# A change to a kernel

A Trainium2 kernel in Tile. Each change is traced through the code before it is run; then its result is given, and at the end why.

## The inputs

From the reference program:

~~~python
D_MODEL = 1024
BATCH = 1
SEQ = 512
DEPTH = 1
D_MIX = 2 * D_MODEL
D_CONV = D_MIX // 2
D_LRU = D_MIX - D_CONV
CONV_GROUPS = 8
LRU_HEADS = 8
LRU_HEAD_DIM = D_LRU // LRU_HEADS
CONV_KERNEL = 31
SHORT_CONV = 4
LRU_C = 8.0
D_IN = 3 * D_CONV + 2 * D_LRU
EPS = 1e-6
N_META = 16
GRID_W = 64
Q_BLOCK = 128
ROPE_THETA = 10000.0
MLA_HEADS = 4
Q_LORA = 256
KV_LORA = 128
NOPE_DIM = 128
ROPE_DIM = 64
V_DIM = 128
QK_DIM = NOPE_DIM + ROPE_DIM
GQA_HEADS = 4
GQA_KV_HEADS = 2
GQA_DIM = 128
AXIAL_HALF = GQA_DIM // 2
MLA_WIDTH = MLA_HEADS * V_DIM
GQA_WIDTH = GQA_HEADS * GQA_DIM
MIX_WIDTH = MLA_WIDTH + GQA_WIDTH
IN_SPLITS = (Q_LORA, KV_LORA, ROPE_DIM, GQA_HEADS * GQA_DIM, GQA_KV_HEADS * GQA_DIM, GQA_KV_HEADS * GQA_DIM)
IN_COLS = sum(IN_SPLITS)
IN_OFFSETS = tuple(int(o) for o in np.cumsum(IN_SPLITS)[:-1])
N_EXPERTS = 32
TOP_K = 4
D_FF = D_MODEL
SWIGLU_LIMIT = 7.0
SWIGLU_ALPHA = 1.702
RMS_EPS = 1e-6
LN_EPS = 1e-5
DEEPNORM_ALPHA = (2.0 * DEPTH) ** 0.25
def setup_inputs(seed=0):
    out = dict(first_inputs(seed))
    for name, value in second_inputs(seed + 1).items():
        if name != "x":
            out[name + "_2"] = value
    return out
def setup_inputs(seed=0):
    import zlib
    import numpy as np
    out = dict(_drawn_inputs(seed))
    spreads = {}
    factors = {'dw_b': 4.444,
     'cln_b': 6.888,
     'pw2_b': 3.803,
     'br': 8.0,
     'bi': 4.67,
     'g_q_a_2': 4.67,
     'g_q_gqa_2': 5.606,
     'g_k_gqa_2': 5.089,
     'b_router_2': 3.538,
     'b_gate_up_2': 8.0,
     'b_down_2': 6.41,
     'ln2_b_2': 2.853}
    for name, (base, spread) in spreads.items():
        noise = np.random.default_rng([zlib.crc32(name.encode()), seed]).standard_normal(out[name].shape)
        drawn = base * np.exp(spread * noise) if base else spread * noise
        out[name] = __import__('jax').numpy.asarray(drawn.astype(out[name].dtype))
    for name, factor in factors.items():
        out[name] = (out[name] * factor).astype(out[name].dtype)
    return out
~~~

## The kernel

This version passes the check below. Parts that the changes do not touch are left out, as marked.

~~~python
from contextlib import ExitStack
import numpy as np
import concourse.bass as bass
import concourse.tile as tile
from concourse import mybir
from concourse._compat import with_exitstack
F32 = mybir.dt.float32
F32R = mybir.dt.float32r
BF16 = mybir.dt.bfloat16
I32 = mybir.dt.int32
AF = mybir.ActivationFunctionType
OP = mybir.AluOpType
PSUM = bass.MemoryType.PSUM
DRAM = bass.MemoryType.DRAM
D = 1024
S = 512
NM = 16
NK = S + NM
HK = NK // 2
# ... lines 20 to 29 left out
def _tables():
    f = np.float32
    inv = (f(10000.0) ** (-np.arange(0, 64, 2, dtype=f) / f(64))).astype(f)
    pos = np.concatenate([np.arange(NM, NK), np.arange(NM)]).astype(f)
# ... lines 34 to 47 left out
    sq = np.zeros((128, 5, 128), f)
    sq[:, 0] = np.eye(128, dtype=f)
    sq[p, 1, swap] = 1.0
    sq[:, 2] = (p[:, None] < p[None, :])
    sq[:, 3] = p[None, :] + f(BIG)
    sq[:, 4, 0] = p
    sq[:, 4, 1:33] = np.arange(32)[None, :]
    sq[:, 4, 33:65] = (p[:, None] % 32 == np.arange(32)[None, :])
    sq[:, 4, 65] = p % 32
    return {"t_rope": np.ascontiguousarray(rope.astype(f)), "t_sq": sq}
class Weights:
    def __init__(self, nc, pools, slots):
        self.nc, self.slots = nc, list(slots)
        self.parts = [(pools, f"wpart{i}") for i in range(2)]
        self.todo, self.raw, self.part = [], [], []
    def add(self, *loads, split=True, n=2048):
        self.todo.append((loads, split, n))
    def issue(self):
        if not self.todo:
            return
        loads, split, n = self.todo.pop(0)
        pool, tag = slot = self.slots.pop(0)
        t = pool.tile([128, 2048], F32, tag=tag, name="wraw", bufs=1)
        for view, src in loads:
            self.nc.sync.dma_start(out=view(t), in_=src)
        self.raw.append((t, split, n, slot))
# ... lines 74 to 76 left out
    def split(self):
        t, s, n, slot = self.raw.pop(0)
        if not s:
            self.part.append((t, slot))
            return
        self.slots.append(slot)
        pool, tag = slot = self.parts.pop(0)
        self.parts.append(slot)
        hi = pool.tile([128, 2048], F32R, tag=tag + "h", name="whi", bufs=1)
        lo = pool.tile([128, 2048], F32R, tag=tag + "l", name="wlo", bufs=1)
        self.nc.scalar.copy(out=hi[:, :n], in_=t[:, :n])
        self.nc.vector.tensor_tensor(out=lo[:, :n], in0=t[:, :n], in1=hi[:, :n].bitcast(F32), op=OP.subtract)
        self.part.append((hi, lo))
        self.issue()
    def release(self, slot):
        self.slots.append(slot)
        self.issue()
    def ahead(self, n):
        while len(self.part) < n and self.raw:
            self.split()
    def get(self, ahead=1):
        self.ahead(1 + ahead)
        return self.part.pop(0)
@with_exitstack
def block_kernel(ctx, tc, A, out, dbg=None, upto=99):
# ... lines 102 to 110 left out
    wp = ctx.enter_context(tc.tile_pool(name="wp", bufs=3))
    msch = ctx.enter_context(ExitStack())
    msch.enter_context(tc.manual_schedule())
    def psa(name="pa", shape=(128, 512)):
        return ps.tile(list(shape), F32, tag="a", name=name, bufs=4)
    def pss(name="pss"):
        return ps.tile([128, 2, 512], F32, tag="s", name=name, bufs=2)
# ... lines 118 to 122 left out
    def split(pl, src, shape, tag, bufs=None, hi_engine=None):
        hi = pl.tile(shape, F32R, tag=tag + "h", name=tag + "h", bufs=bufs)
        lo = pl.tile(shape, F32R, tag=tag + "l", name=tag + "l", bufs=bufs)
        split_to(hi, lo, src)
        return hi, lo
    def split_to(hi, lo, src):
        act.copy(out=hi, in_=src)
        dve.tensor_tensor(out=lo, in0=src, in1=hi.bitcast(F32), op=OP.subtract)
    def bcast(v, pl, tag, bufs=None):
# ... lines 132 to 135 left out
    W = Weights(nc, wp, [(wp, f"wraw{i}") for i in range(RAW)])
# ... lines 137 to 145 left out
    for c in range(8):
        W.add(*[(lambda t, q_=q_: k8(t)[:, :, 128 * q_:128 * q_ + 128],
                 w_in[:, 1024 * q_ + 128 * c:1024 * q_ + 128 * c + 128].rearrange("(k p) n -> p k n", p=128))
                for q_ in range(2)])
    def add_gates(i):
        W.add(*[(lambda t, q_=q_: t[:, 256 * q_:256 * q_ + 256].rearrange("p (h e) -> p h e", h=2),
                 A[w][0, 2 * i:2 * i + 2].rearrange("h p e -> p h e")) for q_, w in enumerate(("wr", "wi"))], split=False)
# ... lines 153 to 156 left out
    for i in range(4):
        add_cols(w_in, 4096 + 256 * i)
        W.add((kn(2, 1024), mod_w[256 * i:256 * i + 256, 2048:3072].rearrange("(k p) n -> p k n", p=128)), split=False)
# ... lines 160 to 177 left out
    for hf in range(2):
        for g in (1, 0):
            W.add((kn(4, 512), w_o[512 * g:512 * g + 512, 512 * hf:512 * hf + 512]
                   .rearrange("(k p) n -> p k n", p=128)))
    b_gu, b_dn = A["b_gate_up_2"][0], A["b_down_2"][0]
    for src, n in ((b_gu, 2 * D), (b_dn, D)):
        W.add(*[(lambda t, q_=q_, n=n: t[32 * q_:32 * q_ + 32, 0:n], src) for q_ in range(2)], split=False)
    w_gu, w_dn = A["w_gate_up_2"][0], A["w_down_2"][0]
    NI = NE + NXS
    G, DN = [(0, q_) for q_ in range(4)] + [(1, q_) for q_ in range(4)], [(2, q_) for q_ in range(4)]
# ... lines 188 to 190 left out
    def add_pass(n, of):
        for e, g, q_ in passes(n):
            gu, dn = of(e)
            w = dn if g == 2 else gu[:, 1024 * g:1024 * g + 1024]
            W.add((kn(2, 1024), w[256 * q_:256 * q_ + 256, :].rearrange("(k p) n -> p k n", p=128)))
# ... lines 196 to 198 left out
    pB = st.enter_context(tc.tile_pool(name="pB", bufs=1))
# ... lines 200 to 215 left out
    ident = sq5[:, 0, :]
    def row_load(i, r0, src):
        pool.dma_start(out=R[r0:r0 + src.shape[0], i, :], in_=src)
# ... lines 219 to 241 left out
    act.activation(out=ss[:, 4:8], in_=ss[:, 0:4], func=AF.Sqrt, scale=1.0 / D, bias=eps[:, 0:1])
    dve.reciprocal(out=ss[:, 8:12], in_=ss[:, 4:8])
    C = const.tile([128, 4, 128], F32, name="C")
    def columns(i):
        pt = psa("ptr")
        pe.transpose(pt[:, 0:128], R[:, i, :], ident)
        act.copy(out=C[:, i, :], in_=pt[:, 0:128])
# ... lines 249 to 252 left out
    g_q_a, g_kv_a, g_q_g, g_k_g = col(8, 2, 3), col(10, 1, 3), col(11, 1, 3), col(12, 1, 3)
# ... lines 254 to 257 left out
    V = const.tile([128, 12, 8], F32, name="V")
    ca, sA, sB, cvec, ncvec = V[:, 0], V[:, 1], V[:, 2], V[:, 3], V[:, 4]
    ptc = psa("ptc")
    pe.transpose(ptc[:, 0:8], Rc, ident[0:8, 0:8])
# ... lines 262 to 273 left out
    for k in range(8):
        pt = psa("ptx")
        for i in range(4):
            pe.transpose(pt[:, 128 * i:128 * i + 128], xt[i][:, 128 * k:128 * k + 128], ident)
        act.copy(out=nT[:, k, :], in_=pt)
# ... lines 279 to 281 left out
    pm = psa("pm")
    for hf in range(2):
        mod_add(7, 1024 * hf, 1024 * hf + 1024)
        for m in range(8 * hf, 8 * hf + 8):
# ... lines 286 to 289 left out
    hh = pB.tile([128, 8, S], F32R, tag="hh", name="hh")
    hl = pB.tile([128, 8, S], F32R, tag="hl", name="hl")
    for k in range(8):
        if k % 2:
            act.activation(out=nT[:, k, :], in_=nT[:, k, :], func=AF.Identity, scale=sA[:, k:k + 1], bias=sB[:, k:k + 1])
# ... lines 295 to 297 left out
        split_to(hh[:, k, :], hl[:, k, :], nT[:, k, :])
        if k == 2:
            W.ahead(1)
    for k in range(8):
        dump(f"hT{k}", nT[:, k, :])
    pX.close()
    stY = ExitStack()
    pY = stY.enter_context(tc.tile_pool(name="pY", bufs=1, side="right"))
    pA = stA.enter_context(tc.tile_pool(name="pA", bufs=1))
    z, t_, q, po, tm = V[:, 5], V[:, 6], V[:, 7], V[:, 8], V[:, 9]
    dve.tensor_scalar(out=tm, in0=lam, scalar1=-1.0, scalar2=None, op0=OP.mult)
    dve.tensor_tensor(out=z, in0=lam, in1=tm, op=OP.min)
    act.activation(out=z, in_=z, func=AF.Exp)
    dve.tensor_scalar(out=po, in0=z, scalar1=2.0, scalar2=None, op0=OP.add)
    dve.reciprocal(out=po, in_=po)
    dve.tensor_tensor(out=t_, in0=z, in1=po, op=OP.mult)
    dve.tensor_tensor(out=q, in0=t_, in1=t_, op=OP.mult)
    dve.tensor_scalar(out=po, in0=q, scalar1=1.0 / 17, scalar2=1.0 / 15, op0=OP.mult, op1=OP.add)
    for n in (13, 11, 9, 7, 5, 3, 1):
        dve.tensor_tensor(out=po, in0=po, in1=q, op=OP.mult)
        dve.tensor_scalar(out=po, in0=po, scalar1=1.0 / n, scalar2=None, op0=OP.add)
    dve.tensor_tensor(out=po, in0=po, in1=t_, op=OP.mult)
    dve.tensor_scalar(out=tm, in0=tm, scalar1=0.0, scalar2=None, op0=OP.max)
    dve.scalar_tensor_tensor(out=tm, in0=po, scalar=2.0, in1=tm, op0=OP.mult, op1=OP.add)
    dve.tensor_scalar(out=cvec, in0=tm, scalar1=-LRU_C, scalar2=None, op0=OP.mult)
    dve.tensor_scalar(out=ncvec, in0=tm, scalar1=LRU_C, scalar2=None, op0=OP.mult)
    bg = []
    def drain(n):
        for _ in range(min(n, len(bg))):
            bg.pop(0)()
    def proj(o, w, m, xs, nk, n):
        (wh, wl) = w
        wv = [t[:, :nk * n].rearrange("p (k n) -> p k n", k=nk) for t in (wh, wl)]
        for k in range(nk):
            mm3(o, [t[:, k, 128 * m:128 * m + 128] for t in wv], [t[:, k, :] for t in xs], k == 0, k == nk - 1)
    acc = pY.tile([128, 8, NK], F32, tag="acc", name="acc")[:, :, 0:S]
# ... lines 334 to 339 stand in the diff
        return ylru[:, c, :]
    VV = 13
    def vv(name):
        return pA.tile([128, S + 32], F32, tag="vv", name=name, bufs=VV)
    vt = {}
    def conv31(c):
        v, st_ = vt[c], {}
        def start():
            st_["o"] = acc[:, c, :] if c in POOL_CONV else pss("pc")[:, 0, :]
            act.activation(out=st_["o"], in_=v[:, 30:30 + S], func=AF.Identity, scale=dw_col(30, c),
# ... lines 350 to 356 stand in the diff
            dve.scalar_tensor_tensor(out=acc[:, c, :] if j == 29 else st_["o"], in0=v[:, j:j + S], scalar=dw_col(j, c),
                                     in1=st_["o"], op0=OP.mult, op1=OP.add)
        if c in POOL_CONV:
            start()
            for j in range(30):
                tap(j)
        else:
            bg.append(start)
            bg.extend((lambda j=j: tap(j)) for j in range(30))
    for c in range(8):
        w = W.get(1)
        pcv, pcg = psa("pcv"), psa("pcg")
        proj(pcv, w, 0, (hh, hl), 8, 256)
        proj(pcg, w, 1, (hh, hl), 8, 256)
        sg = pA.tile([128, S], F32, tag="sg", name="sg", bufs=2)
        act.activation(out=sg, in_=pcg, func=AF.Sigmoid)
        drain(DR_V)
        v = vt[c] = vv("v")
        dve.memset(v[:, 0:30], 0.0)
        dve.tensor_tensor(out=v[:, 30:30 + S], in0=pcv, in1=sg, op=OP.mult)
        conv31(c)
    for c in range(8):
        dump(f"v{c}", vt[c][:, 30:30 + S])
    xs_, xsp, ixs = {}, {}, {}
    lxb = pA.tile([128, 2, S + 4], F32, tag="lx", name="lx")
    def lru_in(p):
        wx = W.get(1)
        for m in range(2):
            c = 2 * p + m
            plx = psa("plx")
# ... lines 387 to 393 stand in the diff
            for j in range(3):
# ... lines 395 to 401 stand in the diff
        g = pB.tile([128, 2, 512], F32R, tag="hm", name="gw")
        split_to(g[:, 0, :], g[:, 1, :], t[:, 0:512])
        W.release(slot)
        W.ahead(1)
        gw.append((g[:, 0, :], g[:, 1, :]))
    def lru_gates(p):
        wri = gw.pop(0)
        for c in (2 * p, 2 * p + 1):
            pr, pi = psa("pr"), psa("pi")
            mm3(pr, [t[:, 128 * (c % 2):128 * (c % 2) + 128] for t in wri], xsp[c], True, True)
            mm3(pi, [t[:, 256 + 128 * (c % 2):384 + 128 * (c % 2)] for t in wri], xsp[c], True, True)
            ix = ixs[c] = vv("ixs")[:, 0:S]
            act.activation(out=r8[:, c, :], in_=pr, func=AF.Sigmoid, bias=br[:, c:c + 1])
            act.activation(out=ix, in_=pi, func=AF.Sigmoid, bias=bi[:, c:c + 1])
            drain(DR_G)
            dve.tensor_tensor(out=ix, in0=ix, in1=xs_[c], op=OP.mult)
    t2 = {}
    def lru_a(cs):
        for c in cs:
            t2[c] = vv("t2")[:, 0:S]
            act.activation(out=t2[c], in_=r8[:, c, :], func=AF.Tanh, scale=ncvec[:, c:c + 1])
            act.activation(out=r8[:, c, :], in_=r8[:, c, :], func=AF.Exp, scale=cvec[:, c:c + 1])
            sqa = pA.tile([128, S], F32, tag="sg", name="sqa", bufs=2)
            act.activation(out=sqa, in_=r8[:, c, :], func=AF.Square)
            dve.scalar_tensor_tensor(out=t2[c], in0=sqa, scalar=1.0, in1=t2[c], op0=OP.add, op1=OP.mult)
    def lru_b(cs):
        for c in cs:
            act.activation(out=t2[c], in_=t2[c], func=AF.Sqrt)
        for c in cs:
            dve.tensor_tensor(out=ixs[c], in0=ixs[c], in1=t2[c], op=OP.mult)
            dve.tensor_tensor_scan(out=t2[c], data0=r8[:, c, :], data1=ixs[c], initial=0.0, op0=OP.mult, op1=OP.add)
# ... lines 433 to 435 left out
    def gate_acc(i):
        wg, slot = W.get(0)
# ... lines 438 to 443 left out
        W.release(slot)
        W.ahead(1)
    def silu_proj(dst, i, mid=None, beside=None):
        w = W.get(1)
        for m in range(2):
# ... lines 449 to 451 left out
            p_ = psa("pcs")
            proj(p_, w, m, (hh, hl), 8, 256)
# ... lines 454 to 461 left out
    gacc = pA.tile([128, 2, S + 4], F32, tag="lx", name="gacc").rearrange("p a b -> p (a b)")[:, 0:D]
# ... lines 463 to 470 left out
    pmu = pss("pmu")[:, 0, :]
# ... lines 472 to 479 left out
    W.ahead(3)
    pst_ = pss("pvar")[:, 0, :]
# ... lines 482 to 488 left out
    act.activation(out=cst[:, 1, :], in_=cst[:, 0, :], func=AF.Sqrt, scale=1.0 / D, bias=eps[:, 0:1])
# ... lines 490 to 492 left out
    prs = pss("prs")[:, 0, :]
    def normal(c):
        dve.tensor_tensor(out=acc[:, c, :], in0=acc[:, c, :], in1=prs, op=OP.mult)
        act.activation(out=acc[:, c, :], in_=acc[:, c, :], func=AF.Silu, scale=ncg[:, c:c + 1], bias=cln_b[:, c:c + 1])
    def chs(c):
        split_to(ch[:, c, :], cl[:, c, :], acc[:, c, :])
    def spread(m):
        if m == 0:
            for i in range(4):
                pe.matmul(prs[:, 128 * i:128 * i + 128], cst[:, 1, i:i + 1].to_broadcast([128, 128]), ident,
# ... lines 503 to 506 left out
    ch = pB.tile([128, 8, S], F32R, tag="hh", name="ch")
    cl = pB.tile([128, 8, S], F32R, tag="hl", name="cl")
# ... lines 509 to 515 left out
    yc = pY.tile([128, 8, NK], F32, tag="acc", name="yc")[:, :, 0:S]
    def yparts(u):
        ys = []
        for n in (2 * u, 2 * u + 1):
            src = yc[:, n, :] if n < 8 else ylru[:, n - 8, :]
            ys.append([pA.tile([128, S + 32], F32R, tag="vv", name="yb", bufs=VV)[:, 0:S] for _ in range(2)])
            split_to(*ys[-1], src)
        return ys
    for i in range(4):
        w = W.get(1)
        pps = [psa("pp"), psa("pp")]
        wv = [t.rearrange("p (k n) -> p k n", k=8) for t in w]
        for k in range(8):
            for m in range(2):
                mm3(pps[m], [t[:, k, 128 * m:128 * m + 128] for t in wv], [t[:, k, :] for t in (ch, cl)], k == 0, k == 7)
# ... lines 531 to 538 left out
            lru_y(range(4, 8))
    ys = yparts(0)
    for c in range(8):
        dump(f"yc{c}", yc[:, c, :])
        dump(f"ylru{c}", ylru[:, c, :])
    vec = pA.tile([128, 4, D], F32, tag="r8", name="vec")
    gb, fin, leg, leb = [vec[:, i, :] for i in range(4)]
    for t, v in ((gb, A["mod_b"][0, 2048:3072]), (fin, A["final_g"]), (leg, A["ln_emb_g_2"]), (leb, A["ln_emb_b_2"])):
        pool.dma_start(out=t, in_=bass.AP(tensor=v.tensor, offset=v.offset, ap=[[0, 128], [1, D]]))
    for hf in range(2):
        pg = pss("pg")[:, 0, :]
        pe.matmul(pg, ones, gacc[:, 512 * hf:512 * hf + 512], start=True, stop=True)
        dve.scalar_tensor_tensor(out=gb[:, 512 * hf:512 * hf + 512], in0=pg, scalar=1.0,
                                 in1=gb[:, 512 * hf:512 * hf + 512], op0=OP.add, op1=OP.add)
    pO = pA
    x2 = pB.tile([128, 4, D], F32, tag="hl", name="x2")
    pool.dma_start(out=x2, in_=x_in.rearrange("(i p) d -> p i d", p=128))
    def ln_stats(pl, src, n, dst, e):
        bs = pl.tile([128, 2, 6], F32, tag="bs", name="bs", bufs=2)
        for q_ in range(2):
            dve.bn_stats(out=bs[:n, q_, :], in_=src[:, 512 * q_:512 * q_ + 512])
        mv = pl.tile([128, 2], F32, tag="mv", name="mv", bufs=2)
        dve.bn_aggr(out=mv[:n], in_=bs[:n])
        act.activation(out=dst[:, 0:1], in_=mv[:n, 1:2], func=AF.Sqrt, bias=eps[:n, e:e + 1])
        dve.reciprocal(out=dst[:, 0:1], in_=dst[:, 0:1])
        dve.scalar_tensor_tensor(out=dst[:, 1:2], in0=mv[:n, 0:1], scalar=-1.0, in1=dst[:, 0:1],
                                 op0=OP.mult, op1=OP.mult)
    def affine(t, n, g, b):
        dve.tensor_tensor(out=t, in0=t, in1=g[:n], op=OP.mult)
        dve.tensor_tensor(out=t, in0=t, in1=b[:n], op=OP.add)
    hm = pB.tile([NM, D], F32, tag="hm", name="hm")
# ... lines 570 to 585 stand in the diff
        ys[u + 1] = yparts(u + 1)
        if u == 4:
            ys[6] = yparts(6)
        for i in range(4):
            out_mm(u, w, ys[u], i)
        if u == 2:
# ... lines 592 to 599 stand in the diff
    hT = [pY.tile([128, 8, NK], F32R, tag=t, name=n) for t, n in (("acc", "hTh"), ("ylru", "hTl"))]
    def emb(i):
        hi_, t = h[:, i, :], ss[:, 16 + 8 * i:24 + 8 * i]
# ... lines 603 to 616 stand in the diff
        act.activation(out=t[:, 5:6], in_=t[:, 5:6], func=AF.Sqrt, bias=eps[:, 1:2])
# ... lines 618 to 643 stand in the diff
    split_to(hT[0][:, :, S:], hT[1][:, :, S:], pt[:, 0:128].rearrange("p (k n) -> p k n", k=8))
    stA.close()
    st1 = ExitStack()
    p1 = st1.enter_context(tc.tile_pool(name="p1", bufs=1))
    pG = st1.enter_context(tc.tile_pool(name="pG", bufs=1))
    scr = pB.tile([128, 8, S], F32, tag="hl", name="scr").rearrange("p a b -> p (a b)")
# ... lines 650 to 663 stand in the diff
        free.extend(ts)
    permr = const.tile([128, 128], F32R, name="permr")
    act.copy(out=permr, in_=sq5[:, 1, :])
    def wide(p):
        return p[:, :, 0:HK]
    def w2(t):
        return t.rearrange("p (a n) -> p a n", a=2)
    def zproj(w, n, cols, meta):
# ... lines 672 to 682 stand in the diff
        return o
    def cslice(c0):
        return lambda t: t[:, c0:c0 + 128]
    stat = const.tile([128, 2, 40], F32, name="stat")
    pool.memset(stat, 1.0)
    sums = psa("sums")
    def colsum(c0, sq, ntile):
        for i in range(ntile):
            m = 128 if i < 4 else NM
            pe.matmul(sums[0:m, 8 * i + c0:8 * i + c0 + 1], sq[:, 128 * i:128 * i + m], ones[:, 0:1],
                      start=True, stop=True)
    def swapped(parts, n):
        if n == S:
            o = psa("psw")
            pe.matmul(o, permr, parts[0], start=True, stop=False)
            pe.matmul(o, permr, parts[1], start=False, stop=True)
            return o
        o = pss("psw")
        for q_ in range(2):
            sl_ = slice(HK * q_, HK * q_ + HK)
            pe.matmul(o[:, q_, 0:HK], permr, parts[0][:, sl_], start=True, stop=False)
            pe.matmul(o[:, q_, 0:HK], permr, parts[1][:, sl_], start=False, stop=True)
        return wide(o)
    def shp(ap, n):
        return ap[:, 0:S] if n == S else w2(ap[:, 0:NK])
    def cosines(zc, n, tab):
        pool.tensor_tensor(out=zc[:, 0:n], in0=zc[:, 0:n], in1=rope[:, 2 * tab, 0:n], op=OP.mult)
    def rotate(zc, parts, n, tab):
        sw = swapped(parts, n)
        t1 = take()
        dve.tensor_tensor(out=shp(t1, n), in0=sw, in1=shp(rope[:, 2 * tab + 1, :], n), op=OP.mult)
        dve.tensor_tensor(out=zc[:, 0:n], in0=zc[:, 0:n], in1=t1[:, 0:n], op=OP.add)
        give(t1)
    def normed(zc, c0):
        o = pss("pbc")
        for i in range(5):
            m = 128 if i < 4 else NM
            f0 = 128 * i
            while f0 < 128 * i + m:
                f1 = min(128 * i + m, HK if f0 < HK else NK)
                q_ = f0 // HK
                pe.matmul(o[:, q_, f0 - HK * q_:f1 - HK * q_],
                          stat[0:m, 1, 8 * i + c0:8 * i + c0 + 1].to_broadcast([m, 128]),
                          ident[0:m, f0 - 128 * i:f1 - 128 * i], start=True, stop=True)
                f0 = f1
        dve.tensor_tensor(out=w2(zc[:, 0:NK]), in0=w2(zc[:, 0:NK]), in1=wide(o), op=OP.mult)
    def stat_rsqrt(c0):
        for lo_, hi_, m in ((0, 4, 128), (4, 5, NM)):
            src, d0, d1 = [t.rearrange("p (i c) -> p i c", c=8)[:, :, c0:c0 + 1] for t in
                           (sums[0:m, 8 * lo_:8 * hi_], stat[0:m, 0, 8 * lo_:8 * hi_], stat[0:m, 1, 8 * lo_:8 * hi_])]
            act.activation(out=d0, in_=src, func=AF.Sqrt, bias=eps[0:m, 0:1])
            dve.reciprocal(out=d1, in_=d0)
    def taken(src, n, gain, scale):
        t = take()
        act.activation(out=shp(t, n), in_=src, func=AF.Copy, scale=gain)
        if scale is None:
            return t
        sq = take()
        act.activation(out=shp(sq, n), in_=src, func=AF.Square, scale=scale)
        return t, sq
    R128 = 128.0 ** -0.5
    QC = 64
    kgp, qgp, qa, kr, kvn, wz = [None] * 2, [None] * 4, [None] * 2, [None], [None], [None]
    def unit(m):
        if m == 0:
            wz[0] = W.get(1)
        return wz[0]
    vg = [pG.tile([128, 5, 256], F32R, tag=t, name=t) for t in ("vgh", "vgl")]
# ... lines 751 to 763 stand in the diff
        colsum(1 + g, sq, 5)
        give(sq)
        stat_rsqrt(1 + g)
        rotate(t, kp, NK, 1)
        yield
        normed(t, 1 + g)
# ... lines 770 to 776 stand in the diff
        stat_rsqrt(0)
        yield
        normed(t, 0)
# ... lines 780 to 786 stand in the diff
        rotate(t, kr[0], NK, 0)
        split_to(kr[0][0], kr[0][1], t)
        give(t)
    def g_qa(m):
        t, sq = taken(zproj(unit(m), 256, cslice(128 * m), False), S, g_q_a[:, m:m + 1], 1.0 / 16)
        qa[m] = split(p1, t[:, 0:S], [128, S], f"qa{m}")
        give(t)
        yield
        colsum(QC + m, sq, 4)
        give(sq)
    def g_qg(hd):
        t, sq = taken(zproj(unit(hd % 2), 256, cslice(128 * (hd % 2)), False), S, g_q_g, R128)
        qp = qgp[hd] = split(pG, t[:, 0:S], [128, S], f"qg{hd}")
        cosines(t, S, 1)
        yield
        colsum(QC + 2 + hd, sq, 4)
        give(sq)
        rotate(t, qp, S, 1)
        split_to(qp[0], qp[1], t[:, 0:S])
        give(t)
    def staggered(gens):
        live = []
        while gens or live:
            if gens:
                live.insert(0, gens.pop(0))
            live = [g for g in live if next(g, live) is not live]
    qr, qn_, kn_, vm = [None] * 2, [None] * 4, [None] * 4, [None] * 2
    def g_qr(pair):
        pq = psa("pqr")
        for k in range(2):
            mm3(pq, [t[:, k, 512 + 128 * pair:640 + 128 * pair] for t in wqv], qa[k], k == 0, k == 1)
        t = taken(pq, S, 1.0, None)
        qp = qr[pair] = split(p1, t[:, 0:S], [128, S], f"qr{pair}")
        cosines(t, S, 0)
        yield
        rotate(t, qp, S, 0)
        split_to(qp[0], qp[1], t[:, 0:S])
        give(t)
    def latent_values(pair, ks=range(5)):
# ... lines 826 to 828 left out
        for i in ks:
            m = 128 if i < 4 else NM
            pv = psa("pvm")
# ... lines 832 to 834 left out
            split_to(vm[pair][0][0:m, i, :], vm[pair][1][0:m, i, :], o_)
    def latent_head(hd):
        pq = psa("pqn")
        for k in range(2):
            mm3(pq, [t[:, k, 128 * hd:128 * hd + 128] for t in wqv], qa[k], k == 0, k == 1)
        qn_[hd] = split(pG, pq, [128, S], f"qg{hd}")
        pk = pss("pkn")
        for q_ in range(2):
            mm3(pk[:, q_, 0:HK], [t[:, 256 * hd:256 * hd + 128] for t in wkv],
                [t[:, HK * q_:HK * q_ + HK] for t in kvn[0]], True, True)
        kn_[hd] = [pG.tile([128, NK], F32R, tag=f"kgp{hd % 2}{t}", name="kn") for t in "hl"]
        act.copy(out=w2(kn_[hd][0]), in_=wide(pk))
        dve.tensor_tensor(out=w2(kn_[hd][1]), in0=wide(pk), in1=w2(kn_[hd][0]).bitcast(F32), op=OP.subtract)
    P = {}
    def scores(hd, i):
        if hd >= 4:
            parts, sc = [(qgp[hd - 4], kgp[(hd - 4) // 2], 0, 128)], hd - 2
        else:
            b0 = 64 * (hd % 2)
            parts, sc = [(qn_[hd], kn_[hd], 0, 128), (qr[hd // 2], kr[0], b0, b0 + 64)], 1
        s_ = pss("psc")
        for q_ in range(2):
            kk = slice(HK * q_, HK * q_ + HK)
            for n, (qp, kp, p0_, p1_) in enumerate(parts):
                mm3(s_[:, q_, 0:HK], [t[p0_:p1_, 128 * i:128 * i + 128] for t in qp],
                    [t[p0_:p1_, kk] for t in kp], n == 0, n == len(parts) - 1)
        mx = const.tile([128, 4], F32, tag="mx", name="mx", bufs=4)
        pp = p1.tile([128, NK], F32, tag="P", name="P", bufs=8)
        dve.tensor_reduce(out=mx[:, 0:1], in_=wide(s_), axis=mybir.AxisListType.XY, op=OP.max)
        dve.tensor_scalar(out=mx[:, 1:2], in0=mx[:, 0:1], scalar1=qsn[:, i, sc:sc + 1], scalar2=None, op0=OP.mult)
        act.activation(out=w2(pp), in_=wide(s_), func=AF.Exp, scale=qst[:, i, sc:sc + 1], bias=mx[:, 1:2],
# ... lines 866 to 873 left out
    def probs_T(hd, kt):
        m = 128 if kt < 4 else NM
        pt = psa("ptp")
        for i in range(4):
            pe.transpose(pt[0:m, 128 * i:128 * i + 128], P[hd, i][:, 128 * kt:128 * kt + m], ident)
        hi, lo = PT[kt] = [pPs[0].tile([128, S], F32R, tag=t, name=t, bufs=3)[0:m] for t in ("PTh", "PTl")]
        act.copy(out=hi, in_=pt[0:m])
        return lambda: dve.tensor_tensor(out=lo, in0=pt[0:m], in1=hi.bitcast(F32), op=OP.subtract)
    o2 = pB.tile([128, 2, S], F32, tag="hm", name="o2")
    po_ = {}
    def values(hd, kt):
        m = 128 if kt < 4 else NM
        v, c0 = (vg, 128 * ((hd - 4) // 2)) if hd >= 4 else (vm[hd // 2], 128 * (hd % 2))
        if kt == 0:
            po_[hd] = psa("pov")
        mm3(po_[hd], [t[0:m, kt, c0:c0 + 128] for t in v], PT.pop(kt), kt == 0, kt == 4)
    osp = []
    def weighed(hd):
        g = hd // 4
        if not osp:
            osp.extend(pB.tile([128, 8, S], F32R, tag=t, name=n) for t, n in (("hl", "osh"), ("hh", "osl")))
        act.activation(out=osp[0][:, hd, :], in_=po_[hd], func=AF.Copy, scale=g_o[:, hd:hd + 1])
        dve.scalar_tensor_tensor(out=osp[1][:, hd, :], in0=po_[hd], scalar=g_o[:, hd:hd + 1],
                                 in1=osp[0][:, hd, :].bitcast(F32), op0=OP.mult, op1=OP.subtract)
        sq = o2[:, g, :] if hd % 4 == 0 else pPs[0].tile([128, S], F32, tag="osq", name="osq", bufs=2)
        act.activation(out=sq, in_=po_[hd], func=AF.Square, scale=512.0 ** -0.5)
        if hd % 4:
            pool.tensor_tensor(out=o2[:, g, :], in0=o2[:, g, :], in1=sq, op=OP.add)
    qst = const.tile([128, 4, 8], F32, name="qst")
    qsn = const.tile([128, 4, 8], F32, name="qsn")
    def g_scales():
        act.copy(out=qst[:, :, 0:6], in_=sums[:, QC:QC + 32].rearrange("p (i c) -> p i c", c=8)[:, :, 0:6])
        dve.tensor_tensor(out=qst[:, :, 1:2], in0=qst[:, :, 0:1], in1=qst[:, :, 1:2], op=OP.add)
        act.activation(out=qst[:, :, 1:6], in_=qst[:, :, 1:6], func=AF.Sqrt, bias=eps[:, 0:1])
        dve.reciprocal(out=qst[:, :, 1:6], in_=qst[:, :, 1:6])
        dve.tensor_scalar(out=qst[:, :, 1:2], in0=qst[:, :, 1:2], scalar1=192.0 ** -0.5, scalar2=None, op0=OP.mult)
        dve.tensor_scalar(out=qst[:, :, 2:6], in0=qst[:, :, 2:6], scalar1=R128, scalar2=None, op0=OP.mult)
        dve.tensor_scalar(out=qsn[:, :, 1:6], in0=qst[:, :, 1:6], scalar1=-1.0, scalar2=None, op0=OP.mult)
        yield
    def g_scores(i):
        scores(heads[0], i)
        yield
        divide()
    wqv, wkv, qrs, pPs = [], [], [g_qr(0), g_qr(1)], []
    def g_first(pair):
        if pair == 0:
            wqv.extend(t[:, 0:1536].rearrange("p (k n) -> p k n", k=2) for t in W.get(1))
            wkv.extend(t[:, 0:1024] for t in W.get(0))
            stY.close()
            pPs.append(st1.enter_context(tc.tile_pool(name="pP", bufs=1, side="right")))
        next(qrs[pair])
        yield
    def g_values(ks):
# ... lines 927 to 933 stand in the diff
    beside = {2: [(latent_head, 0)], 3: [(latent_head, 1)], 4: [(latent_head, 2)],
              5: [(latent_head, 3), (latent_values, 1)]}
    for s_, hd in enumerate(heads):
        for kt in range(5):
            if s_ == 7 and late:
                divide()
            rest = probs_T(hd, kt)
            if kt < 4 and s_ < 7:
                scores(heads[s_ + 1], kt)
            if len(late) > (kt < 4):
                divide()
            rest()
            if s_ == 0 and kt in (1, 2):
                next(qrs[kt - 1], None)
            if kt == 0 and s_:
                values(heads[s_ - 1], 4)
            if kt == 1 and s_:
                weighed(heads[s_ - 1])
            if kt:
                values(hd, kt - 1)
        for f, *a in beside.get(s_, []):
            f(*a)
        if s_ > 5:
            W.ahead(s_ - 5)
    values(heads[7], 4)
    weighed(heads[7])
    rst = const.tile([128, 4, 2], F32, name="rst")
    def o_scales():
        pso = psa("pso")
        for g in range(2):
# ... lines 964 to 966 left out
        act.activation(out=rst, in_=pso[:, 0:8].rearrange("p (i g) -> p i g", i=4), func=AF.Sqrt, bias=eps[:, 0:1])
# ... lines 968 to 983 left out
    W.parts.insert(0, (pK, "wpart2"))
    bgu = pK.tile([64, 2 * D], F32R, tag="bgu", name="bgu")
    bdn = pK.tile([64, D], F32R, tag="bdn", name="bdn")
    def biases(dst, n):
        bt, slot = W.get(0)
# ... lines 989 to 996 left out
        W.release(slot)
# ... lines 998 to 1010 left out
    def norm1(i):
        hi_ = hr[:, i, :]
        st_ = ss[:, 40 + 2 * i:42 + 2 * i]
        ln_stats(pC, hi_, 128, st_, 1)
        act.activation(out=hi_, in_=hi_, func=AF.Identity, scale=st_[:, 0:1], bias=st_[:, 1:2])
        affine(hi_, 128, l1g, l1b)
        pool.dma_start(out=h1_d[128 * i:128 * i + 128, :], in_=hi_)
    def logits(i):
        hi_ = hr[:, i, :]
        pt = pss("pth1")
        for k in range(8):
            pe.transpose(pt[:, k // 4, 128 * (k % 4):128 * (k % 4) + 128], hi_[:, 128 * k:128 * k + 128], ident)
        hT1 = pC.tile([128, 8, 128], F32, tag="hT1", name="hT1", bufs=2)
        act.copy(out=hT1, in_=pt.rearrange("p a (k n) -> p (a k) n", k=4))
        pl_ = psa("plog")
# ... lines 1026 to 1028 left out
        h2 = pB.tile([128, D], F32, tag="hm", name="h2")
        act.activation(out=h2, in_=hi_, func=AF.Copy, scale=ALPHA)
        pool.dma_start(out=acc_d[128 * i:128 * i + 128, :], in_=h2)
    for hf in range(2):
        sl_ = slice(512 * hf, 512 * hf + 512)
        wb = [t.rearrange("p (k n) -> p k n", k=4) for t in W.get(1)]
        wa = [t.rearrange("p (k n) -> p k n", k=4) for t in W.get(1)]
        for i in range(4):
            pa, pb = psa("pwa"), psa("pwb")
# ... lines 1038 to 1040 left out
            if hf == 0 and i == 0:
                o_scales()
            t1 = pC.tile([128, 512], F32, tag="t1", name="t1", bufs=3)
            act.activation(out=t1, in_=pa, func=AF.Copy, scale=rst[:, i, 0:1])
            dve.scalar_tensor_tensor(out=t1, in0=pb, scalar=rst[:, i, 1:2], in1=t1, op0=OP.mult, op1=OP.add)
            dve.scalar_tensor_tensor(out=hr[:, i, sl_], in0=hr[:, i, sl_], scalar=ALPHA, in1=t1, op0=OP.mult, op1=OP.add)
            if hf:
# ... lines 1048 to 1067 left out
    pp_ = psa("ppos")
# ... lines 1069 to 1073 left out
    for i in range(4):
        act.activation(out=ex[:, i, :], in_=lg[:, i, 0:NE], func=AF.Exp, bias=nmx[:, i:i + 1])
# ... lines 1076 to 1093 left out
    def rows_at(oh, cols):
        pi_ = psa("pidx")
# ... lines 1096 to 1170 left out
    def transposed(xg, a):
        pt = psa("pxt")
        for k in range(4):
            pe.transpose(pt[:, 128 * k:128 * k + 128], xg[:, 512 * a + 128 * k:512 * a + 128 * k + 128], ident)
        return slice(4 * a, 4 * a + 4), pt.rearrange("p (k n) -> p k n", k=4)
    def swiglu(pg, ac):
# ... lines 1177 to 1179 left out
        act.activation(out=sg, in_=v2[:, :, :, 0], func=AF.Sigmoid, scale=1.702)
# ... lines 1181 to 1187 left out
    def act_T(ac, c):
        pt = psa("pat")
        for j in range(2):
            pe.transpose(pt[:, 128 * j:128 * j + 128], ac[:, 256 * c + 128 * j:256 * c + 128 * j + 128], ident)
        return slice(2 * c, 2 * c + 2), pt[:, 0:256].rearrange("p (k n) -> p k n", k=2)
    def into(parts, k, src):
        split_to(*[t[:, k, :] for t in parts], src)
    W.slots += [(pM, f"wraw{RAW + i}") for i in range(RAWX)]
    W.parts.append((pM, "wpart3"))
# ... lines 1197 to 1223 left out
    def xpose(n):
        it = its[n]
        it["pt"] = [transposed(it["xg"], a) for a in range(2)]
    def xparts(n):
        it = its[n]
        it["xp"] = [pM.tile([128, 8, 128], F32R, tag=t, name=t, bufs=2) for t in ("xTh", "xTl")]
        for pt in it["pt"]:
            into(it["xp"], *pt)
# ... lines 1232 to 1235 left out
            it["at"] = [pM.tile([128, 8, 128], F32R, tag=t, name=t) for t in ("ath", "atl")]
# ... lines 1237 to 1242 left out
    def finish(n):
        it = its.pop(n)
        y = pM.tile([128, D], F32, tag="y", name="y")
        act.activation(out=y.rearrange("p (a n) -> p a n", a=2), in_=it["acc"][2], func=AF.Copy, scale=it["gt"])
# ... lines 1247 to 1255 left out
    before = {0: [], 1: [(at_parts, -1, 2), (at_parts, -1, 3)], 2: [(place, 2)], 4: [(finish, -1), (gather, 2)],
              5: [(xparts, 1)], 6: [(glu, 0, 0)], 9: [(at_parts, 0, 0), (at_parts, 0, 1)], 10: [(glu, 0, 1)]}
# ... lines 1258 to 1268 left out
    for n in range(NI + 1):
# ... lines 1270 to 1280 left out
        for p, (e, g, q_) in zip(where, passes(n)):
            run(before.get(p, []), n)
            it = its[e]
            wh, wl = [t.rearrange("p (k n) -> p k n", k=2) for t in W.get(AHEAD - 1)]
            if q_ == 0:
                bias = bgu[:, 1024 * g:1024 * g + 1024] if g < 2 else bdn
                acc = pss("pg")
                it.setdefault("acc", {})[g] = acc
                for c in range(2):
                    pe.matmul(acc[:, c, :], it["se"], bias[:, 512 * c:512 * c + 512], start=True, stop=False)
            acc, src = it["acc"][g], it["xp"] if g < 2 else it["at"]
            for k in range(2):
                sh, sl_ = [t[:, 2 * q_ + k, :] for t in src]
                last = q_ == 3 and k == 1
# ... lines 1295 to 1297 left out
                if k == 0:
                    run(midst.get(p, []), n)
            W.ahead(AHEAD)
# ... lines 1301 to 1303 left out
    with tc.For_i(NXS, total, 1) as it:
        with tc.manual_schedule():
# ... lines 1306 to 1328 left out
            for g, (w, bias, src) in enumerate(((gu[:, 0:D], bguf[:, 0:D], xT), (gu[:, D:], bguf[:, D:], xT),
                                                (dn, bdnf, aT))):
                p_ = pss("pg")
                for c in range(2):
                    pe.matmul(p_[:, c, :], se, bias[:, 512 * c:512 * c + 512], start=True, stop=False)
                for q_ in range(4):
# ... lines 1335 to 1337 left out
                    sp.dma_start(out=t, in_=w[256 * q_:256 * q_ + 256, :].rearrange("(k p) n -> p k n", p=128))
                    for k in range(2):
                        for c in range(2):
                            pe.matmul(p_[:, c, :], src[:, 2 * q_ + k, :], t[:, k, 512 * c:512 * c + 512],
                                      start=False, stop=(q_ == 3 and k == 1))
# ... lines 1343 to 1347 left out
                else:
                    act.activation(out=y.rearrange("p (a n) -> p a n", a=2), in_=p_, func=AF.Copy, scale=gt)
# ... lines 1350 to 1358 left out
    for i in range(4):
        st_ = ss[:, 48 + 2 * i:50 + 2 * i]
        ln_stats(pF, hf_[i], 128, st_, 1)
        act.activation(out=hf_[i], in_=hf_[i], func=AF.Identity, scale=st_[:, 0:1], bias=st_[:, 1:2])
# ... lines 1363 to 1386 left out
~~~

## The check

Each version is built for the chip and then run in the instruction-level simulator with its race detector on. The run must end, and the outputs must be finite and agree with the reference within bounds. A version can fail by a data race, a semaphore race, a deadlock, NaN or inf, wrong values, a read of memory that it has not written, or a refusal by the build. The simulator fills memory that was never written with NaN and refuses most reads of bytes that still belong to an earlier tile. Tile gives a tile its slot at its first write; tiles of one tag take their slots in the order in which the code first writes them, while other ready work may be reordered; a deadlock over slots is found when the kernel is built. The race detector takes semaphore waits and drains, with what follows from them, as order. Queue order serves between TensorE's matmuls and transposes, except in the row-tile case below; on another engine it does not order a compute instruction's write after an earlier compute instruction's read, whatever the distance. It also counts as data races, when nothing orders them, two engines on one PSUM bank and 32-partition quadrant, reads included; two matmuls from different row tiles of one tiling mode into one bank and quadrant; and two Pool instructions in which different Q7 cores both read or both write the same 16 partitions, the cores being counted from each operand's start partition. A wait on an engine's compute instruction covers its earlier compute instructions. Most reads of SBUF or PSUM bytes last written under another tensor's name are refused, padding included.

## Change 1, to the kernel above

~~~diff
--- before.py
+++ after.py
@@ -334,6 +334,7 @@
     scs = [pA.tile([128, 4, S], F32, tag=t, name=t) for t in ("scsh", "scsl")]
     r8 = pA.tile([128, 8, S], F32, tag="r8", name="r8")
     ylru = pY.tile([128, 8, NK], F32, tag="ylru", name="ylru")[:, :, 0:S]
+    spare = [pA.tile([128, 4 * S], F32R, tag=t, name=t) for t in ("spareh", "sparel")]
     def scs_(c):
         return scs[c // 4][:, c % 4, :]
     def ylru_(c):
@@ -350,7 +351,7 @@
                            bias=dw_b[:, c:c + 1])
         def tap(j):
             if c in POOL_CONV:
-                pr_ = pA.tile([128, S], F32, tag="prod", name="prod", bufs=2)
+                pr_ = spare[1][:, S * (2 + j % 2):S * (3 + j % 2)].bitcast(F32)
                 pool.tensor_scalar(out=pr_, in0=v[:, j:j + S], scalar1=dw_col(j, c), scalar2=0.0, op0=OP.mult, op1=OP.add)
                 pool.tensor_tensor(out=st_["o"], in0=st_["o"], in1=pr_, op=OP.add)
                 return
@@ -387,7 +388,7 @@
             proj(plx, wx, m, (hh, hl), 8, 256)
             lx = lxb[:, m, 0:S + 3]
             dve.memset(lx[:, 0:3], 0.0)
-            xs = pA.tile([128, S], F32, tag="xs", name="xs", bufs=2)
+            xs = spare[1][:, S * (c % 2):S * (c % 2 + 1)].bitcast(F32)
             act.copy(out=lx[:, 3:], in_=plx)
             act.activation(out=xs, in_=plx, func=AF.Identity, scale=sc_w[:, 24 + c:25 + c], bias=sc_b[:, c:c + 1])
             drain(DR_LX)
@@ -395,7 +396,8 @@
                 dve.scalar_tensor_tensor(out=xs, in0=lx[:, j:j + S], scalar=sc_w[:, 8 * j + c:8 * j + c + 1], in1=xs,
                                          op0=OP.mult, op1=OP.add)
             xs_[c] = xs
-            xsp[c] = split(pA, xs, [128, S], "xsp", bufs=2)
+            xsp[c] = [spare[0][:, S * (2 * (c % 2) + n):S * (2 * (c % 2) + n + 1)] for n in range(2)]
+            split_to(*xsp[c], xs)
     gw = []
     def gate_weights():
         t, slot = W.get(0)
@@ -570,16 +572,17 @@
     pool.dma_start(out=hm, in_=A["meta_tokens_2"])
     acc8 = [psa("po0"), psa("po1"), psa("po2"), psa("po3")]
     s2 = [pss("po4"), pss("po5")]
-    po = [s2[0], s2[1], acc8[0:2], acc8[2:4]]
+    po = [acc8[0:2], acc8[2:4], s2[0], s2[1]]
     def po_(i, hf):
-        return po[i][:, hf, :] if i < 2 else po[i][hf]
+        return po[i][hf] if i < 2 else po[i][:, hf, :]
     def out_mm(u, w, ys, i):
         for kk in range(2):
             for hf in range(2):
                 mm3(po_(i, hf), [t[:, 128 * i:128 * i + 128] for t in ys[kk]],
                     [t[:, 1024 * kk + 512 * hf:1024 * kk + 512 * hf + 512] for t in w], u == 0 and kk == 0,
                     u == 7 and kk == 1)
-    W.parts.insert(0, (pA, "scs"))
+    extra = [(pA, "scs"), (pA, "spare")]
+    W.parts[0:0] = extra
     ys = {0: ys}
     for u in range(5):
         w = W.get(1)
@@ -592,8 +595,9 @@
             ln_stats(pO, hm, NM, ss[0:NM, 16:18], 1)
             dve.tensor_scalar(out=hm, in0=hm, scalar1=ss[0:NM, 16:17], scalar2=ss[0:NM, 17:18], op0=OP.mult, op1=OP.add)
             affine(hm, NM, leg, leb)
-    w5, w6, w7 = W.get(2), W.get(1), W.get(0)
-    W.parts.remove((pA, "scs"))
+    w5, w6, w7, wvg = W.get(3), W.get(2), W.get(1), W.get(0)
+    for slot in extra:
+        W.parts.remove(slot)
     ys[7] = yparts(7)
     h = pB.tile([128, 4, D], F32, tag="hh", name="h")
     h_d = dram.tile([S, D], F32, name="h_d")
@@ -603,14 +607,15 @@
         for hf in range(2):
             sl_ = slice(512 * hf, 512 * hf + 512)
             dve.tensor_tensor(out=h[:, i, sl_], in0=po_(i, hf), in1=gb[:, sl_], op=OP.mult)
-        dve.tensor_tensor(out=hi_, in0=hi_, in1=x2[:, i, :], op=OP.add)
+        x_ = x2[:, i, :]
+        dve.tensor_tensor(out=hi_, in0=hi_, in1=x_, op=OP.add)
         junk = pA.tile([128, D], F32, tag="lx", name="junk2")
         act.activation(out=junk, in_=hi_, func=AF.Square, accum_out=t[:, 0:1])
         act.activation(out=t[:, 1:2], in_=t[:, 0:1], func=AF.Sqrt, scale=1.0 / D, bias=eps[:, 0:1])
-        dve.tensor_tensor(out=hi_, in0=hi_, in1=fin, op=OP.mult)
+        dve.tensor_tensor(out=x_, in0=hi_, in1=fin, op=OP.mult)
         bs = pA.tile([128, 2, 6], F32, tag="bs", name="bs", bufs=2)
         for q_ in range(2):
-            dve.bn_stats(out=bs[:, q_, :], in_=hi_[:, 512 * q_:512 * q_ + 512])
+            dve.bn_stats(out=bs[:, q_, :], in_=x_[:, 512 * q_:512 * q_ + 512])
         dve.reciprocal(out=t[:, 2:3], in_=t[:, 1:2])
         dve.bn_aggr(out=t[:, 3:5], in_=bs)
         dve.tensor_scalar(out=t[:, 5:6], in0=t[:, 4:5], scalar1=t[:, 2:3], scalar2=t[:, 2:3], op0=OP.mult, op1=OP.mult)
@@ -618,26 +623,24 @@
         dve.reciprocal(out=t[:, 5:6], in_=t[:, 5:6])
         dve.tensor_tensor(out=t[:, 6:7], in0=t[:, 5:6], in1=t[:, 2:3], op=OP.mult)
         dve.scalar_tensor_tensor(out=t[:, 7:8], in0=t[:, 3:4], scalar=-1.0, in1=t[:, 6:7], op0=OP.mult, op1=OP.mult)
-        act.activation(out=hi_, in_=hi_, func=AF.Identity, scale=t[:, 6:7], bias=t[:, 7:8])
+        act.activation(out=hi_, in_=x_, func=AF.Identity, scale=t[:, 6:7], bias=t[:, 7:8])
         eng = dve if i == 3 else pool
         eng.tensor_tensor(out=hi_, in0=hi_, in1=leg, op=OP.mult)
         eng.tensor_tensor(out=hi_, in0=hi_, in1=leb, op=OP.add)
         pool.dma_start(out=h_d[128 * i:128 * i + 128, :], in_=hi_)
         dump(f"h_{i}", hi_)
     def h_T(i):
-        pt = pss("pth")
-        for k in range(8):
-            pe.transpose(pt[:, k // 4, 128 * (k % 4):128 * (k % 4) + 128], h[:, i, 128 * k:128 * k + 128], ident)
-        src = pt.rearrange("p a (k n) -> p (a k) n", k=4)
-        split_to(hT[0][:, :, 128 * i:128 * i + 128], hT[1][:, :, 128 * i:128 * i + 128], src)
+        for a in range(2):
+            pt = psa("pth")
+            for k in range(4):
+                pe.transpose(pt[:, 128 * k:128 * k + 128], h[:, i, 512 * a + 128 * k:512 * a + 128 * k + 128], ident)
+            split_to(*[t[:, 4 * a:4 * a + 4, 128 * i:128 * i + 128] for t in hT], pt.rearrange("p (k n) -> p k n", k=4))
     for i in range(4):
         for u, w in ((5, w5), (6, w6), (7, w7)):
             out_mm(u, w, ys[u], i)
-        if i == 3:
-            W.ahead(1)
         emb(i)
-        if i in (1, 2):
-            h_T(i - 1)
+        if i > 1:
+            h_T(i - 2)
     pt = psa("pthm")
     for k in range(8):
         pe.transpose(pt[:, 16 * k:16 * k + 16], hm[:, 128 * k:128 * k + 128], ident[0:NM, 0:NM])
@@ -650,14 +653,6 @@
     rope = scr[:, 0:4 * NK].rearrange("p (t n) -> p t n", t=4)
     pool.dma_start(out=rope, in_=A["t_rope"])
     free = [scr[:, NK * n:NK * n + NK] for n in range(4, 7)]
-    def h_last():
-        h_T(2)
-        yield
-    def h_very_last():
-        h_T(3)
-        scr2 = pB.tile([128, 8, S], F32, tag="hh", name="scr2").rearrange("p a b -> p (a b)")
-        free.extend(scr2[:, NK * n:NK * n + NK] for n in range(7))
-        yield
     def take():
         return free.pop(0)
     def give(*ts):
@@ -672,11 +667,11 @@
         wv = [t[:, :8 * n].rearrange("p (k n) -> p k n", k=8) for t in w]
         if meta:
             o = pss("pz")
-            for q_ in range(2):
+            def half(q_):
                 for k in range(8):
                     mm3(o[:, q_, 0:HK], [cols(t[:, k, :]) for t in wv],
                         [t[:, k, HK * q_:HK * q_ + HK] for t in hT], k == 0, k == 7)
-            return wide(o)
+            return wide(o), half
         o = psa("pz")
         for k in range(8):
             mm3(o, [cols(t[:, k, :]) for t in wv], [t[:, k, 0:S] for t in hT], k == 0, k == 7)
@@ -751,13 +746,16 @@
     def g_vg(i):
         m = 128 if i < 4 else NM
         pv = psa("pvg")
-        wv = [t.rearrange("p (k n) -> p k n", k=8) for t in unit(i)]
+        wv = [t.rearrange("p (k n) -> p k n", k=8) for t in wvg]
         for k in range(8):
             mm3(pv[0:m, 0:256], [t[:, k, 128 * i:128 * i + m] for t in hT], [t[:, k, :] for t in wv], k == 0, k == 7)
         split_to(vg[0][0:m, i, :], vg[1][0:m, i, :], pv[0:m, 0:256])
         yield
     def g_kg(g):
-        t, sq = taken(zproj(unit(g), 256, cslice(128 * g), True), NK, g_k_g, R128)
+        o, half = zproj(unit(g), 256, cslice(128 * g), True)
+        half(0)
+        half(1)
+        t, sq = taken(o, NK, g_k_g, R128)
         kp = kgp[g] = split(pG, t, [128, NK], f"kgp{g}")
         cosines(t, NK, 1)
         yield
@@ -770,7 +768,12 @@
         split_to(kp[0], kp[1], t)
         give(t)
     def g_kv():
-        t, sq = taken(zproj(unit(0), 256, cslice(0), True), NK, g_kv_a, R128)
+        wz[0] = W.get(0)
+        o, half = zproj(wz[0], 256, cslice(0), True)
+        half(0)
+        yield
+        half(1)
+        t, sq = taken(o, NK, g_kv_a, R128)
         yield
         colsum(0, sq, 5)
         give(sq)
@@ -780,7 +783,11 @@
         kvn[0] = split(p1, t, [128, NK], "kvn")
         give(t)
     def g_kpe():
-        t = taken(zproj(unit(1), 256, cslice(128), True), NK, 1.0, None)
+        o, half = zproj(unit(1), 256, cslice(128), True)
+        half(0)
+        yield
+        half(1)
+        t = taken(o, NK, 1.0, None)
         kr[0] = split(p1, t, [128, NK], "kr")
         cosines(t, NK, 0)
         yield
@@ -927,7 +934,20 @@
         latent_values(0, ks)
         yield
     heads = [4, 5, 6, 7, 0, 1, 2, 3]
-    staggered([g_vg(0), h_last(), g_vg(1), g_vg(2), h_very_last(), g_vg(4), g_vg(3)] + [g_kv(), g_kpe()] + [g_kg(g) for g in range(2)]
+    vgs, latent = [g_vg(i) for i in range(5)], [g_kv(), g_kpe()]
+    for g in vgs[0:2]:
+        next(g)
+    h_T(2)
+    next(vgs[2])
+    for g in latent:
+        next(g)
+    def g_ahead():
+        W.ahead(1)
+        yield
+    h_T(3)
+    scr2 = pB.tile([128, 8, S], F32, tag="hh", name="scr2").rearrange("p a b -> p (a b)")
+    free.extend(scr2[:, NK * n:NK * n + NK] for n in range(7))
+    staggered(latent + vgs[3:] + [g_ahead()] + [g_kg(g) for g in range(2)]
               + [g_qg(hd) for hd in range(4)] + [g_qa(m) for m in range(2)]
               + [g_first(0), g_scales(), g_scores(0), g_first(1), g_scores(1), g_values((0, 1)),
                  g_scores(2), g_values((2, 3, 4)), g_scores(3)])
~~~

### Trace

1. The hunks, in the diff's order.
   - `spare`: two pA tiles [128, 2048] F32R, tags `spareh` and `sparel`.
   - `tap`: product in `spare[1]` columns 1024..2047, replacing tag `prod`.
   - `lru_in`: `xs` in `spare[1]` columns 0..1023, and `xsp` in the four slices of `spare[0]`. Tags `xs` and `xsp` go.
   - `po`: rows 0 and 1 on four tag-`a` banks, rows 2 and 3 on tag `s`. `W.parts` gains `spare` beside `scs`.
   - `W.get(3), W.get(2), W.get(1), W.get(0)` adds `wvg`. Both extra slots are removed.
   - `emb`: the product with `fin` goes to `x2[:, i, :]`.
   - `h_T`: two `psa` tiles per row block, called for i-2. `W.ahead(1)` goes.
   - `h_last` and `h_very_last` are removed. `zproj` with meta returns a `half` function. `g_vg` reads `wvg`; `g_kv` and `g_kpe` are cut in two.
   - Before `staggered`, some generators are stepped by hand, with `h_T(2)` and `h_T(3)` among them.

2. Space in pA. Added: 2 x 8192 = 16384 bytes. Removed: prod 2 x 2048, xs 2 x 2048, xsph and xspl 4 x 2048, so 16384 bytes. The net is zero as far as the printed lines show.

3. Do slices of `spare[1]` collide? prod uses S*(2+j%2), so 1024..1535 and 1536..2047. xs uses 0..511 and 512..1023. They are disjoint. For j=0, 1 and 29 the slices are 2, 3 and 3. Tap j=2 rewrites what tap 0's `tensor_tensor` read on Pool. This is a write after a read on one engine, where queue order does not serve, so a wait is needed. Both are accesses to one tile and Tile tracks that dependency. The passing code relies on the same tracking in `lxb`, where `dve.memset(lx[:, 0:3], 0.0)` rewrites bytes that DVE taps read a pair earlier. Closed.

4. Is an `xs` overwritten before its gate reads it? Channel c+2 now reuses channel c's slice by plain overwrite. The call order of `lru_gates` is left out. With the old two slots, the ACT write of xs c+2 had to wait for the release of xs c, whose last reader is `dve.tensor_tensor(out=ix, in0=ix, in1=xs_[c]` after ACT sigmoids. Had gates(p) come after lru_in(p+1), ACT would have waited on its own later sigmoid and the old kernel would have deadlocked. It passed, so the gates come first and the overwrite is harmless. `xsp` is parallel: for c even slices 0 and 1, for c odd 2 and 3. Matmul operands there are written through F32R views by `split_to`. The F32 views that are written lie only in `spare[1]`, which no matmul reads before it is reused.

5. Weight slots. After the `yc` loop's last `W.get(1)`, one part (u=0) is ahead, with parts [a, b] and u0 in b. After the insert: [scs, spare, a, b].
   - Splits: u1 scs, u2 spare, u3 a, u4 b, u5 scs (at u=4).
   - `W.get(3)`: u6 spare, u7 a, wvg b.
   
   Does `wvg` outlive its pool? It is read after `stA.close()`, but b is in `wp`. w5 and w6 are in pA and their last `out_mm` is at i=3, before the close. If omitted lines 531 to 538 had split one more part, the sequence would be u2 scs, u3 spare, u4 b, u5 a, u6 scs, u7 spare, wvg b, again in `wp`. Each slot's former reader (u1 to u4) has been issued by the time it is rewritten. `remove` finds both tuples, since each split appends its tuple again.

6. Parts after removal: [a, b]. `g_kv`'s `W.get(0)` splits the kv weight into a, over w7, whose reads were issued at i=3. `g_ahead` splits the kg weight into b, over `wvg`. Are vg3 and vg4 issued by then? Rounds of `staggered`: 1 adds kv, 2 adds kpe, 3 vg3, 4 vg4, 5 g_ahead. Yes. Round 6: `g_kg(0)` calls `unit(0)`, so `W.get(1)` takes b and splits the next into a, after kv half 1 (round 1) and kpe half 1 (round 2). `g_kpe` calls `unit(1)` and gets `wz[0]`, set by `g_kv` just before. The weight order vg, kv/kpe, kg is as before.

7. PSUM in the final loop. i=0 uses po0 and po1, i=1 po2 and po3, i=2 and 3 the two `s` tiles. `h_T(0)` comes after `emb(2)` and takes two `a` slots, those of po0 and po1, last read in `emb(0)`. `h_T(1)` takes po2 and po3 after `emb(3)`. `pthm` waits for the first `pth`, whose two readers are already queued. No wait points at a later instruction.

8. kv and kpe each open a `pz` of tag `s` and hold both slots from half 0 to half 1. Does another `pss` fall between? `h_T(3)` now uses `psa`, and round 1 goes straight to `half(1)` and `taken` for kv. kpe finishes in round 2. The next `pss` is kpe's `psw` in round 3. Halves lie in separate banks of [128, 2, 512], so the start of half 1 does not clear half 0's bits: the Trainium skill's PSUM page bounds the clear to the one 2 KiB bank.

9. Are all hT columns written before they are read? vg0 and vg1 read 0..255, written by h_T(0) and h_T(1). Half 0 reads 0..263, and h_T(2) wrote 256..383. vg2 follows h_T(2). Half 1 reads 264..527, with h_T(3) and the meta split (512..527) issued before. vg3 reads 384..511 and vg4 512..527, in later rounds.

10. `emb`. ACT's Identity now overwrites `hi_`, which ACT's Square read, and no DVE write of `hi_` lies between. What orders it? `dve.reciprocal(out=t[:, 2:3], in_=t[:, 1:2])` waits for ACT's Sqrt, which is after Square, and Identity waits for `t[:, 7:8]`, derived from it. A wait on an engine's compute instruction covers its earlier compute instructions, so Square is covered. DVE's read of `hi_` in the `fin` product precedes `t[:, 7:8]` on DVE and is covered too. `x2` had been read by the add; the product writes it only after reading the add's result. Values are unchanged: Square sees the pre-`fin` row and bn_stats the product. The tag-`hl` `scr` is first written by the rope DMA, after Identity on row 3 releases `x2`.

11. The `hh` turn. `scr2` is made after `h_T(3)`, the last reader of `h`, and its slices join `free` before any `take`. kv takes two in round 1 and kpe one in round 2; ten are on hand and the later stages keep their spacing. The omitted bodies between are unchanged.

12. Engine rules: Pool touches only SBUF in `tap`; PE writes only PSUM; `sums` gets its slot at kv's colsum in round 2 with three `a` slots left, as many as before.

13. Weighing. No fault was found. The riskiest new access is `g_vg(3)` and `g_vg(4)` reading `wvg` after the pA pool has closed and shortly before its slot is reused. The split order that ends in `wp`, and the list order `latent + vgs[3:] + [g_ahead()]`, close it. Left-out lines that might use the removed tags or move a split leave a small doubt. The forecast is a pass.

Verdict before the run: it passes the check (chance of passing: 88 in 100).

### Result

The version passed the check.

## Why change 1 passed

A near version deadlocked:

~~~text
DeadlockException: Deadlock detected!
Tile whi_3244 (needed by I-3246, InstTensorCopy from kernel.py::87) is waiting for a slot of tag 'wpart0h' of pool 'wp' (bufs=1); all of that tag's slots are held by whi_2839.
Tile wraw_3248 (needed by I-3249, InstDMACopy from kernel.py::72) is waiting for a slot of tag 'wraw1' of pool 'wp' (bufs=1); all of that tag's slots are held by wraw_2843.
If the tiles on a line above must be live at the same time, raise bufs= for their tag or give some of them another tag.
  line 1399, in kernel: with tile.TileContext(nc) as tc:
~~~

From that version to this one:

~~~diff
--- before.py
+++ after.py
@@ -769,5 +769,6 @@
         give(t)
     def g_kv():
-        o, half = zproj(unit(0), 256, cslice(0), True)
+        wz[0] = W.get(0)
+        o, half = zproj(wz[0], 256, cslice(0), True)
         half(0)
         yield
@@ -941,8 +942,11 @@
     for g in latent:
         next(g)
+    def g_ahead():
+        W.ahead(1)
+        yield
     h_T(3)
     scr2 = pB.tile([128, 8, S], F32, tag="hh", name="scr2").rearrange("p a b -> p (a b)")
     free.extend(scr2[:, NK * n:NK * n + NK] for n in range(7))
-    staggered(latent + vgs[3:] + [g_kg(g) for g in range(2)]
+    staggered(latent + vgs[3:] + [g_ahead()] + [g_kg(g) for g in range(2)]
               + [g_qg(hd) for hd in range(4)] + [g_qa(m) for m in range(2)]
               + [g_first(0), g_scales(), g_scores(0), g_first(1), g_scores(1), g_values((0, 1)),
~~~

The riskiest place is the part slot that holds `wvg`. `W` turns the `wp` parts over in order, and `g_vg` reads `wvg` until `vgs[4]`. Once `scs` and `spare` are removed, the first split goes to w7's slot and the second to `wvg`'s slot.

In the near version `g_kv` called `unit(0)`, that is `W.get(1)`. With no part ready, it split two weights on the first `next(g)`: kv, then kg. The kg copy is placed on ACT ahead of `h_T(3)` and of vg3 and vg4, which still read `wvg`. ACT runs in order under `manual_schedule`. The copy waits for those matmuls, and vg3 needs hT columns that a later ACT copy writes.

The message fits: an `InstTensorCopy` at the `hi` copy waits for `wpart0h`, held by `whi_2839`, which is likely `wvg`'s. The `wraw1` line is likely a consequence, a refill waiting for a raw tile that the stuck split still has to read.

Now `wz[0] = W.get(0)` splits kv alone. `g_ahead` runs `W.ahead(1)` in round 5, after vg3 (round 3) and vg4 (round 4). The deciding rule is in the code and message: with `bufs=1`, a slot's next write must not be queued ahead of work that its holder's last readers need.

On a chip. No chip run of this version is shown, and a pass in the simulator leaves that open.

The trace in hindsight. The forecast was right. Steps 5 and 6 decided it: `wvg` is the last split and sits in a `wp` slot, kv goes over w7, and kg goes over `wvg` only in round 5, after rounds 3 and 4 issued vg3 and vg4. The near version's message and the two places that differ fit this slot as the dangerous one.

Step 4 inferred the unprinted order of `lru_gates` from the passing kernel's slots. Step 5 assumed that lines 531 to 538 split at most one more part, and step 11 took the omitted generator bodies as unchanged. The pass settles these doubts for the build and the simulator, along with the reuse of `spare` slices in step 3.

To carry over. When a prefetching weight queue gains a tile that stays live across several generators, count how many splits each `get` makes and which slot each takes, and check that every remaining reader of that slot's holder, with the copies it depends on, is issued before the split that overwrites it.
